# A change to a kernel

A Trainium2 kernel in raw Bass. Each change is traced through the code before it is run; then its result is given, and at the end why.

## The inputs

From the reference program:

~~~python
D_MODEL = 1024
BATCH = 1
SEQ = 512
DEPTH = 2
DEC_BATCH = 8
DEC_SEQ = 8
PAST_LEN = 4096
PAGE_SIZE = 128
H_RET = 4
DK_RET = D_MODEL // 8
DV_RET = D_MODEL // 4
D_RET_QK = H_RET * DK_RET
D_RET_V = H_RET * DV_RET
RET_CHUNK = 128
ROPE_BASE = 10000.0
D_LRU = D_MODEL
N_LRU_BLOCKS = 8
LRU_BLOCK = D_LRU // N_LRU_BLOCKS
CONV_W = 4
RG_C = 8.0
D_FF = 4 * D_MODEL
NORM_EPS = 1e-6
GN_EPS = 1e-5
D_IN = 2 * D_RET_QK + 2 * D_RET_V + 2 * D_LRU + 2 * D_MODEL
kernel_name = 'hybrid_retention_rglru_adaln_step'
_drawn_inputs = setup_inputs
def setup_inputs(seed: int = 0) -> dict:
    key = jax.random.key(seed)
    ks = jax.random.split(key, 32)
    f32 = jnp.float32
    def nrm(k, shape, scale):
        return jax.random.normal(k, shape, f32) * scale
    u = jax.random.uniform(ks[20], (DEPTH, D_LRU), f32, 0.9, 0.999)
    a0 = u ** (1.0 / RG_C)
    lru_lambda = jnp.log(a0) - jnp.log1p(-a0)
    return {
        'x_prompt': nrm(ks[0], (BATCH, SEQ, D_MODEL), 1.0),
        'x_sample': nrm(ks[1], (DEC_BATCH, DEC_SEQ, D_MODEL), 1.0),
        'c_prompt': nrm(ks[2], (BATCH, D_MODEL), 1.0),
        'c_sample': nrm(ks[3], (DEC_BATCH, D_MODEL), 1.0),
        'state_ret': nrm(ks[4], (DEPTH, DEC_BATCH, H_RET, DK_RET, DV_RET), 0.5),
        'state_lru': nrm(ks[5], (DEPTH, DEC_BATCH, D_LRU), 0.5),
        'state_conv': nrm(ks[6], (DEPTH, DEC_BATCH, CONV_W - 1, D_LRU), 1.0),
        'w_ada': nrm(ks[7], (DEPTH, D_MODEL, 6 * D_MODEL), 0.5 * D_MODEL ** -0.5),
        'b_ada': nrm(ks[8], (DEPTH, 6 * D_MODEL), 0.01),
        'norm1_g': 1.0 + nrm(ks[9], (DEPTH, D_MODEL), 0.02),
        'norm2_g': 1.0 + nrm(ks[10], (DEPTH, D_MODEL), 0.02),
        'w_in': nrm(ks[11], (DEPTH, D_MODEL, D_IN), D_MODEL ** -0.5),
        'w_proj_ret': nrm(ks[12], (DEPTH, D_RET_V, D_MODEL), D_RET_V ** -0.5),
        'w_proj_lru': nrm(ks[13], (DEPTH, D_LRU, D_MODEL), D_LRU ** -0.5),
        'w_out': nrm(ks[14], (DEPTH, D_MODEL, D_MODEL), D_MODEL ** -0.5),
        'conv_w': nrm(ks[15], (DEPTH, CONV_W, D_LRU), CONV_W ** -0.5),
        'conv_b': nrm(ks[16], (DEPTH, D_LRU), 0.01),
        'w_rg_a': nrm(ks[17], (DEPTH, N_LRU_BLOCKS, LRU_BLOCK, LRU_BLOCK), LRU_BLOCK ** -0.5),
        'b_rg_a': nrm(ks[18], (DEPTH, D_LRU), 0.01),
        'w_rg_x': nrm(ks[19], (DEPTH, N_LRU_BLOCKS, LRU_BLOCK, LRU_BLOCK), LRU_BLOCK ** -0.5),
        'b_rg_x': nrm(ks[21], (DEPTH, D_LRU), 0.01),
        'lru_lambda': lru_lambda,
        'w_mlp1': nrm(ks[22], (DEPTH, D_MODEL, D_FF), D_MODEL ** -0.5),
        'w_mlp2': nrm(ks[23], (DEPTH, D_FF, D_MODEL), D_FF ** -0.5),
        'final_g': 1.0 + nrm(ks[24], (D_MODEL,), 0.02),
    }
def setup_inputs(seed=0):
    import zlib
    import numpy as np
    out = dict(_drawn_inputs(seed))
    spreads = {}
    factors = {'norm2_g': 4.523, 'b_rg_a': 38.392, 'b_rg_x': 8.0, 'final_g': 8.224}
    for name, (base, spread) in spreads.items():
        noise = np.random.default_rng([zlib.crc32(name.encode()), seed]).standard_normal(out[name].shape)
        drawn = base * np.exp(spread * noise) if base else spread * noise
        out[name] = __import__('jax').numpy.asarray(drawn.astype(out[name].dtype))
    for name, factor in factors.items():
        out[name] = (out[name] * factor).astype(out[name].dtype)
    return out
~~~

## The kernel

This version passes the check below. Parts that the changes do not touch are left out, as marked.

~~~python
from contextlib import ExitStack
import numpy as np
import concourse.bass as bass
from concourse import mybir
F32 = mybir.dt.float32
F32R = mybir.dt.float32r
ALU = mybir.AluOpType
ACT = mybir.ActivationFunctionType
DM, SEQ, DEPTH, DB, DS, PAST = 1024, 512, 2, 8, 8, 4096
HEADS, DK, DV, CHUNK = 4, 128, 256, 128
NORM_EPS, GN_EPS, DEC_W = 1e-6, 1e-5, 4
KT = DM // 128
HALF_P, HALF_S = SEQ // 2, DB * DS // 2
HALF = HALF_P + HALF_S
TOK = 2 * HALF
GROUPS = 1 + DB
ADA_COLS = 6 * DM
ADA_GROUPS = ADA_COLS // 512
ADA_FIRST = ADA_GROUPS * 5 // 6
NB_S = DB * DS
AT_Q, AT_K, AT_V = 0, 4, 8
AT_MA, AT_G, AT_XL, AT_GL, AT_RET, AT_MB, AT_LRU, AT_OUT = (16 + 8 * n for n in range(8))
AT_MLP = AT_OUT + 8
QUARTERS = 4
LAYER_TILES = AT_MLP + QUARTERS * 16
STREAM = DEPTH * LAYER_TILES + 4
# ... lines 27 to 33 left out
NCONST = _n
S_BADA, S_G1, S_G2, S_CW, S_CB, S_BA, S_BX, S_LAM, NSMALL = 0, 48, 56, 64, 96, 104, 112, 120, 128
class Chain:
    def __init__(self, eng, sem, base):
        self.eng, self.sem, self.base, self.n = eng, sem, base, 0
    def link(self, ins, carry=None):
        self.n += 1
        ins.then_inc(self.sem, 1)
        self.eng.wait_ge(self.sem, self.base + self.n)
        if carry is not None:
            carry(self.eng)
def one(buf, m):
    return buf[:, bass.ds(m, 1), :].rearrange("p o (a b) -> p (o a) b", a=2)
def prompt(tile):
    return tile[:, :, 0:HALF_P]
def sample(tile):
    return tile[:, :, HALF_P:HALF]
def build(nc, stream, ada_in, x_in, c_in, small_in, fg_in, h0_in, conv_in, wrg_in, state_in, const_in,
          y_out, ret_p_out, lru_out, conv_out, ret_s_out):
    ctx = ExitStack()
    with ctx:
        at = [(nc.sbuf_base + 31) // 32 * 32]
        def place(name, shape, dt=F32, offset=None):
            size = int(np.prod(shape[1:])) * 4
            if offset is None:
                offset = at[0]
                at[0] += (size + 31) // 32 * 32
                assert at[0] <= nc.sbuf_usable_end, (name, at[0])
            t = nc.alloc_sbuf_tensor_at(name, shape, dt, offset=offset)
            offs[name] = offset
            return t
        offs = {}
        raw = place("raw", [128, 4, 1024])
        weight_h = place("weight_h", [128, 2, 1024], F32R)
        weight_l = place("weight_l", [128, 2, 1024], F32R)
        x = place("x", [128, KT, TOK])
# ... lines 70 to 119 left out
        def cst(name, rows=128):
            a, b = _off[name]
            return const[0:rows, a:b]
# ... lines 123 to 130 left out
        acc = [ctx.enter_context(nc.psum_tensor(f"acc{n}", [128, 2, 512], F32)) for n in range(2)]
        misc = ctx.enter_context(nc.psum_tensor("misc", [128, 4, 512], F32))
        def sem(name):
            return ctx.enter_context(nc.semaphore(name))
        raw_loaded = [sem(f"raw_loaded{n}") for n in range(4)]
        h_split, l_split, tile_done, acc_free = sem("h_split"), sem("l_split"), sem("tile_done"), sem("acc_free")
        small_loaded, const_loaded = sem("small_loaded"), sem("const_loaded")
        params_loaded, setup_act, setup_dve = sem("params_loaded"), sem("setup_act"), sem("setup_dve")
        c_loaded = sem("c_loaded")
        ada_loaded = [sem(f"ada_loaded{n}") for n in range(4)]
        ada_used, ada_copied = sem("ada_used"), sem("ada_copied")
        ada_turned, ada_out_ready, ada_ready, scales_ready = sem("ada_turned"), sem("ada_out_ready"), sem("ada_ready"), sem("scales_ready")
        squares_ready, square_chain, mean_ready, std_ready = sem("squares_ready"), sem("square_chain"), sem("mean_ready"), sem("std_ready")
        rstd_ready, xn_ready, xn_chain, h_rounded, h_ready = sem("rstd_ready"), sem("xn_ready"), sem("xn_chain"), sem("h_rounded"), sem("h_ready")
        qk_ready, v_turned, v_ready = sem("qk_ready"), sem("v_turned"), sem("v_ready")
        ma_ready = sem("ma_ready")
        stage_ready, scores_ready, masked_ready = sem("stage_ready"), sem("scores_ready"), sem("masked_ready")
        o_ready, s_ready, mv_ready, gstd_ready, norm_chain = sem("o_ready"), sem("s_ready"), sem("mv_ready"), sem("gstd_ready"), sem("norm_chain")
        on_ready, on_turned, o_t_ready, ret_p_stored = sem("on_ready"), sem("on_turned"), sem("o_t_ready"), sem("ret_p_stored")
        state_loaded, state_stored = [sem(f"state_loaded{n}") for n in range(2)], [sem(f"state_stored{n}") for n in range(2)]
        s_stage_ready, s_scores_ready, s_masked_ready = sem("s_stage_ready"), sem("s_scores_ready"), sem("s_masked_ready")
        s_o_ready, s_update_ready, s_state_ready = sem("s_o_ready"), sem("s_update_ready"), sem("s_state_ready")
        s_mv_ready, s_gstd_ready, s_chain, s_on_ready = sem("s_mv_ready"), sem("s_gstd_ready"), sem("s_chain"), sem("s_on_ready")
        s_turned, s_o_t_ready = sem("s_turned"), sem("s_o_t_ready")
        g_sig, g_silu, g_gated, g_rounded, o_split = sem("g_sig"), sem("g_silu"), sem("g_gated"), sem("g_rounded"), sem("o_split")
        ret_mixed = sem("ret_mixed")
        conv_chain, conv_kept = sem("conv_chain"), sem("conv_kept")
        wrg_loaded = [sem(f"wrg_loaded{n}") for n in range(2)]
        gates_ready, gates_read, r_ready, a_ready, e_ready, e_root = sem("gates_ready"), sem("gates_read"), sem("r_ready"), sem("a_ready"), sem("e_ready"), sem("e_root")
        lru_chain, cube_chain, cube_ready, gelu_tanh, gelu_ready = (
            sem("lru_chain"), sem("cube_chain"), sem("cube_ready"), sem("gelu_tanh"), sem("gelu_ready"))
        lru_u_ready, scans_done, y_ready, y_rounded = sem("lru_u_ready"), sem("scans_done"), sem("y_ready"), sem("y_rounded")
        mb_sig, mb_chain, m_ready, m_rounded, m_split = sem("mb_sig"), sem("mb_chain"), sem("m_ready"), sem("m_rounded"), sem("m_split")
        gate_chain, x_mixed, x_mlp = sem("gate_chain"), sem("x_mixed"), sem("x_mlp")
        relu_ready, u_ready, u_rounded, u_split = sem("relu_ready"), sem("u_ready"), sem("u_rounded"), sem("u_split")
        y_done, stored, waited = sem("y_done"), sem("stored"), sem("waited")
        first_squares = sem("first_squares")
        def carry(eng):
            eng.sem_inc(waited, 1)
        start_at_1 = {
            "dve": (x_mlp, x_mixed, qk_ready, conv_kept, lru_u_ready, scans_done, y_ready, gelu_ready, s_ready),
            "act": (v_ready, o_t_ready, s_o_t_ready, gates_read, state_stored[0], state_stored[1], ret_p_stored),
            "pe": (o_ready, s_o_ready),
            "pool": (o_split,),
        }
        block = ctx.enter_context(nc.Block())
        @block.sync
        def _(sp):
            def load(t, slot):
                sp.dma_start(raw[:, slot, :], stream[bass.ds(t, 1)].rearrange("o p n -> (o p) n")).then_inc(raw_loaded[slot], 16)
            def load_range(lay, first, count):
                with sp.Fori(0, count // 4) as i:
                    for j in range(4):
                        sp.wait_ge(l_split, lay * LAYER_TILES + i * 4 + (first + j + 1))
                        load(lay * LAYER_TILES + i * 4 + (first + j + 4), j)
            def load_ada(lay, first, groups, left, count):
                def load_tile(t, slot):
                    sp.wait_ge(ada_used, t + 1)
                    sp.dma_start(ada_raw[slot][:], ada_in[bass.ds(t, 1)].rearrange("o p n -> (o p) n")).then_inc(ada_loaded[slot], 16)
                for j in range(4):
                    if j == 3:
                        sp.wait_ge(left, count)
                        carry(sp)
                    load_tile(lay * (ADA_GROUPS * 4) + (first * 4 + j), j)
                with sp.Fori(0, groups - 1) as i:
                    for j in range(4):
                        load_tile(lay * (ADA_GROUPS * 4) + i * 4 + (first * 4 + j + 4), j)
            with sp.Fori(0, DEPTH) as lay:
                load_ada(lay, 0, ADA_FIRST, x_mlp, lay * 32 + 1)
                load_range(lay, 0, AT_MLP)
                load_ada(lay, ADA_FIRST, ADA_GROUPS - ADA_FIRST, tile_done, lay * LAYER_TILES + AT_MLP)
                load_range(lay, AT_MLP, LAYER_TILES - AT_MLP)
        @block.scalar
        def _(act):
            A = nc.scalar.activation
            for one_more in start_at_1["act"]:
                act.sem_inc(one_more, 1)
            act.dma_start(tmp[:, 0, 0:KT * GROUPS], c_in).then_inc(c_loaded, 16)
            act.dma_start(small[:], small_in).then_inc(small_loaded, 16)
            for t in range(2):
                act.dma_start(raw[:, t, :], stream[t]).then_inc(raw_loaded[t], 16)
            act.dma_start(const[:], const_in).then_inc(const_loaded, 16)
            for dst, src in [(x[:], x_in), (fg[:], fg_in), (h0[:], h0_in), (conv0[:], conv_in)]:
                act.dma_start(dst, src).then_inc(params_loaded, 16)
            for t in range(2, 4):
                act.dma_start(raw[:, t, :], stream[t]).then_inc(raw_loaded[t], 16)
            act.wait_ge(c_loaded, 16)
            c_raw, c_sig, c_silu = (tmp[:, n, 0:KT * GROUPS] for n in range(3))
            A(c_sig, c_raw, ACT.Sigmoid).then_inc(setup_act, 1)
            act.wait_ge(small_loaded, 16)
            lam = small[:, :, S_LAM:S_LAM + KT]
            e_abs, e_neg = tmp[:, 3, 0:16].rearrange("p (l k) -> p l k", l=2), tmp[:, 4, 0:16]
            A(e_abs, lam, ACT.Abs).then_inc(setup_act, 1)
            act.wait_ge(setup_act, 2)
            A(e_neg, tmp[:, 3, 0:16], ACT.Exp, scale=-1.0).then_inc(setup_act, 1)
            for t in range(2):
                act.dma_start(wrg[:, t, :], wrg_in[t]).then_inc(wrg_loaded[t], 16)
            for t in range(2):
                act.wait_ge(raw_loaded[t], 16)
                A(weight_h[:, t, :], raw[:, t, :], ACT.Copy).then_inc(h_split, 1)
            def split_h(lay, off, i, j):
                act.wait_ge(tile_done, lay * LAYER_TILES + i * 4 + (off + j + 1))
                act.wait_ge(raw_loaded[(j + 2) % 4], lay * (LAYER_TILES * 4) + i * 16 + 16 * (off // 4 + (j + 2) // 4 + 1))
                A(weight_h[:, j % 2, :], raw[:, (j + 2) % 4, :], ACT.Copy).then_inc(h_split, 1)
            def copied(lay, off, i, j):
                act.wait_ge(acc_free, lay * LAYER_TILES + i * 4 + (off + j + 3))
            def plain(lay, off, iters):
                with act.Fori(0, iters) as i:
                    for j in range(4):
                        split_h(lay, off, i, j)
            def ada_row_out(n, g):
                act.wait_ge(ada_used, n * 4 + 8)
                A(ada_row[0:GROUPS, :], misc[0:GROUPS, 2 + g, :], ACT.Copy).then_inc(ada_copied, 1)
            def ada_sum_out(n, g):
                act.wait_ge(ada_turned, n + 1)
                act.wait_ge(ada_ready, n + 1)
                A(ada_sum[:, g], misc[:, 2 + g, 0:384].rearrange("p (q c) -> p q c", q=4)[:, :, 0:GROUPS], ACT.Copy).then_inc(ada_out_ready, 1)
            def ada_groups(lay, first, groups):
                with act.Fori(0, groups // 2) as i:
                    for g in range(2):
                        n = lay * ADA_GROUPS + i * 2 + (first + g)
                        ada_row_out(n, g)
                        ada_sum_out(n, g)
            def norm_std(lay, which):
                act.wait_ge(mean_ready, lay * 2 + which + 1)
                A(qk[:, 2, :].rearrange("p (a b) -> p a b", a=2), misc[:, 0:2, 0:HALF], ACT.Sqrt, bias=eps_n[:]).then_inc(std_ready, 1)
            def norm_tile(lay, which, m, scale, shift_at):
                act.wait_ge(xn_ready, lay * 16 + (which * KT + 1) + m)
                sc = scale[:, bass.ds(m, 1), 0:1].rearrange("p o a -> p (o a)")
                sh = ada[:, bass.ds(m + shift_at, 1), 0:1].rearrange("p o a -> p (o a)")
                A(prompt(one(mix, m)), prompt(one(tmp, m)), ACT.Identity, bias=sh, scale=sc)
                A(prompt(one(h_hi, m)), prompt(one(tmp, m)), ACT.Identity, bias=sh, scale=sc)
                A(sample(one(h_hi, m)), sample(one(mix, m)), ACT.Copy).then_inc(h_rounded, 1)
            with act.Fori(0, DEPTH) as lay:
                ada_groups(lay, 0, 4)
                norm_std(lay, 0)
                with act.Fori(0, 2) as i:
                    for g in range(2):
                        for j in range(2):
                            norm_tile(lay, 0, i * 4 + (g * 2 + j), scale1, 0)
                        ada_row_out(lay * ADA_GROUPS + i * 2 + (4 + g), g)
                        ada_sum_out(lay * ADA_GROUPS + i * 2 + (4 + g), g)
                ada_groups(lay, 8, ADA_FIRST - 8)
                for j in range(4):
                    split_h(lay, AT_Q, 0, j)
                for j in range(4):
                    split_h(lay, AT_K, 0, j)
                with act.Fori(0, 2) as i:
                    for j in range(4):
                        split_h(lay, AT_V, i, j)
                        n, m = lay * 8 + i * 4 + j, i * 4 + j
                        act.wait_ge(v_turned, n + 1)
                        A(v_tok[:, :, bass.ds(m * 128, 128)], misc[:, 0, :].rearrange("p (c d) -> p c d", c=4), ACT.Copy)
                        A(v_s[0:NB_S, bass.ds(m * 128, 128)], misc[0:NB_S, 1, 0:128], ACT.Copy).then_inc(v_ready, 1)
                def o_evac(i, c, n):
                    act.wait_ge(on_turned, n + 1)
                    dst = o_t[:, bass.ds(i * 4, 4), (c // 2) * HALF + (c % 2) * CHUNK:(c // 2) * HALF + (c % 2) * CHUNK + CHUNK]
                    A(dst, misc[:, 3, :].rearrange("p (c d) -> p c d", c=4), ACT.Copy).then_inc(o_t_ready, 1)
                with act.Fori(0, 2) as i:
                    for c in range(4):
                        n = lay * 8 + i * 4 + c
                        if c:
                            o_evac(i, c - 1, lay * 8 + i * 4 + (c - 1))
                        split_h(lay, AT_MA, i, c)
                        copied(lay, AT_MA, i, c)
                        A(one(mix, i * 4 + c), one(mix, i * 4 + c), ACT.Sigmoid).then_inc(ma_ready, 1)
                        act.wait_ge(mv_ready, n + 1)
                        A(gstd[:], mv[:, :, 1], ACT.Sqrt, bias=eps_g[:]).then_inc(gstd_ready, 1)
                    o_evac(i, 3, n)
                    act.wait_ge(s_ready, n + 1 + 1)
                    act.dma_start(ret_p_out[bass.ds(lay * 4 + i * 2, 2)].rearrange("h p n -> p h n"), s_p[:]).then_inc(ret_p_stored, 16)
                act.wait_ge(ret_p_stored, lay * 32 + 32 + 1)
                def load_state(i, e):
                    act.wait_ge(state_stored[e], lay * 32 + i * 16 + 1)
                    act.dma_start(s_s[:, e], state_in[bass.ds(lay, 1), :, bass.ds(i * 2 + e, 1)].rearrange("l b h p n -> p (l b h) n")).then_inc(state_loaded[e], 16)
                with act.Fori(0, 2) as i:
                    for j in range(4):
# ... lines 308 to 316 left out
                        else:
                            act.wait_ge(s_turned, n + 1)
                            for half in range(2):
                                last = A(sample(one(o_t, i * 4 + (2 * e + half))), misc[:, 1, 256 + 64 * half:320 + 64 * half].rearrange("p (a b) -> p a b", a=2), ACT.Copy)
                            last.then_inc(s_o_t_ready, 1)
                            act.wait_ge(s_state_ready, n * 4 + 4)
# ... lines 323 to 325 left out
                with act.Fori(0, 2) as i:
                    for j in range(4):
                        n, m = lay * 8 + i * 4 + j, i * 4 + j
                        split_h(lay, AT_XL, i, j)
                        act.wait_ge(g_gated, n + 1)
                        A(one(b_hi, m), one(tmp, m), ACT.Copy).then_inc(g_rounded, 1)
                def lru_gates(m, slot):
                    lm = lay * 8 + m
# ... lines 334 to 346 left out
                def gelu(i, j):
                    act.wait_ge(cube_ready, lay * 8 + i * 4 + (j + 1))
                    A(side[:, j % 2, 0:TOK], side[:, j % 2, 0:TOK], ACT.Tanh, scale=0.7978845608028654).then_inc(gelu_tanh, 1)
# ... lines 350 to 365 left out
                with act.Fori(0, 2) as i:
                    for j in range(4):
# ... lines 368 to 370 left out
                        A(one(tmp, m), acc[j % 2][:, :, 0:HALF], ACT.Sigmoid).then_inc(mb_sig, 1)
                        A(one(b_hi, m), one(qk, m), ACT.Copy).then_inc(y_rounded, 1)
                plain(lay, AT_LRU, 1)
                zero = lay * 0
# ... lines 375 to 377 left out
                for m in range(KT):
                    act.wait_ge(m_ready, lay * 8 + m + 1)
                    A(one(b_hi, zero + m), one(mix, zero + m), ACT.Copy).then_inc(m_rounded, 1)
                split_h(lay, AT_LRU + 4, zero, 3)
                plain(lay, AT_OUT, 2)
                n = lay * ADA_GROUPS + ADA_FIRST
                ada_row_out(n, 0)
                norm_std(lay, 1)
                ada_sum_out(n, 0)
                for m in range(KT):
                    norm_tile(lay, 1, m, scale2, 3 * KT)
                    if m == 2:
                        ada_row_out(n + 1, 1)
                    if m == 4:
                        ada_sum_out(n + 1, 1)
                with act.Fori(0, QUARTERS) as qt:
                    with act.Fori(0, 2) as i:
                        for j in range(4):
                            n, m = lay * 32 + qt * 8 + i * 4 + j, i * 4 + j
                            split_h(lay, AT_MLP, qt * 4 + i, j)
                            act.wait_ge(u_ready, n + 1)
                            A(one(b_hi, m), tmp[:, 2 + j % 2, :].rearrange("p (a b) -> p a b", a=2), ACT.Copy).then_inc(u_rounded, 1)
                    with act.Fori(0, 2) as i:
                        for j in range(4):
                            split_h(lay, AT_MLP + 8, qt * 4 + i, j)
            act.wait_ge(mean_ready, 2 * DEPTH + 1)
            A(qk[:, 2, :].rearrange("p (a b) -> p a b", a=2), misc[:, 0:2, 0:HALF], ACT.Sqrt, bias=eps_n[:]).then_inc(std_ready, 1)
            act.wait_ge(y_ready, DEPTH * 8 + 1)
            act.wait_ge(conv_kept, DEPTH * 8 + 1)
            act.dma_start(lru_out, lru_c[:]).then_inc(stored, 16)
            act.dma_start(conv_out, conv_c[:]).then_inc(stored, 16)
            act.wait_ge(y_done, KT)
            act.dma_start(y_out, tmp[:]).then_inc(stored, 16)
            act.wait_ge(stored, 48)
            for j in range(2):
                act.wait_ge(wrg_loaded[j], 16 * (DEPTH * KT // 2 + 1))
            for j in range(4):
                act.wait_ge(raw_loaded[j], 16 * (STREAM // 4))
        @block.vector
        def _(dve):
            V = nc.vector
            dve.sem_inc(acc_free, 2)
            for one_more in start_at_1["dve"]:
                dve.sem_inc(one_more, 1)
            V.memset(eps_n[:], NORM_EPS)
            V.memset(eps_g[:], GN_EPS)
            dve.wait_ge(setup_act, 1)
            V.tensor_tensor(c_act[:], tmp[:, 0, 0:KT * GROUPS], tmp[:, 1, 0:KT * GROUPS], ALU.mult).then_inc(setup_dve, 1)
            V.memset(q_sm[:], 0.0)
            V.memset(p_ms[:], 0.0)
            dve.wait_ge(setup_act, 3)
            lam = small[:, :, S_LAM:S_LAM + KT]
            e, d, s, s2, p, rl = (tmp[:, 4, 16 * n:16 * n + 16] for n in range(6))
            ch = Chain(dve, setup_dve, 1)
            ch.link(V.tensor_scalar(d, e, 2.0, None, ALU.add))
            ch.link(V.reciprocal(p, d))
            ch.link(V.tensor_tensor(s, e, p, ALU.mult))
            ch.link(V.tensor_tensor(s2, s, s, ALU.mult))
            ch.link(V.tensor_scalar(p, s2, 1.0 / 15, None, ALU.mult))
            for k in (13, 11, 9, 7, 5, 3):
                ch.link(V.scalar_tensor_tensor(p, p, 1.0 / k, s2, ALU.add, ALU.mult))
            ch.link(V.scalar_tensor_tensor(p, p, 1.0, s, ALU.add, ALU.mult))
            ch.link(V.tensor_scalar(rl.rearrange("p (l k) -> p l k", l=2), lam, -1.0, 0.0, ALU.mult, ALU.max))
            ch.link(V.scalar_tensor_tensor(s, p, 2.0, rl, ALU.mult, ALU.add))
            V.tensor_scalar(sp_pos[:], s, 8.0, None, ALU.mult)
            V.tensor_scalar(sp_neg[:], s, -8.0, None, ALU.mult)
            V.tensor_scalar(half_ba[:].rearrange("p (l k) -> p l k", l=2), small[:, :, S_BA:S_BA + KT], 0.5, None, ALU.mult)
            ch.link(V.tensor_scalar(half_bx[:].rearrange("p (l k) -> p l k", l=2), small[:, :, S_BX:S_BX + KT], 0.5, None, ALU.mult))
            dve.wait_ge(params_loaded, 16 * 4)
            dve.wait_ge(const_loaded, 16)
            V.memset(qk[:, 0, :], 0.0).then_inc(setup_dve, 1)
            with dve.Fori(0, KT) as m:
                row = x[:, bass.ds(m, 1), :].rearrange("p o n -> p (o n)")
                V.tensor_tensor(qk[:, 1, :], row, row, ALU.mult).then_inc(first_squares, 1)
                dve.wait_ge(first_squares, m * 2 + 1)
                V.tensor_tensor(qk[:, 0, :], qk[:, 0, :], qk[:, 1, :], ALU.add).then_inc(first_squares, 1)
                dve.wait_ge(first_squares, m * 2 + 2)
            dve.sem_inc(squares_ready, 1)
            for t in range(2):
                dve.wait_ge(h_split, t + 1)
                V.tensor_tensor(weight_l[:, t, :], raw[:, t, :], weight_h[:, t, :].bitcast(F32), ALU.subtract).then_inc(l_split, 1)
            def split_l(lay, off, i, j):
                dve.wait_ge(h_split, lay * LAYER_TILES + i * 4 + (off + j + 3))
                V.tensor_tensor(weight_l[:, j % 2, :], raw[:, (j + 2) % 4, :], weight_h[:, j % 2, :].bitcast(F32), ALU.subtract).then_inc(l_split, 1)
            def done(lay, off, i, j):
                dve.wait_ge(tile_done, lay * LAYER_TILES + i * 4 + (off + j + 1))
            def copied(lay, off, i, j):
                dve.wait_ge(acc_free, lay * LAYER_TILES + i * 4 + (off + j + 3))
            def norm(lay, which, scale, shift_at):
                n = lay * 2 + which
                std, rstd = qk[:, 2, :], qk[:, 3, :]
                rv = rstd.rearrange("p (a b) -> p a b", a=2)
                dve.wait_ge(std_ready, n + 1)
                V.reciprocal(rstd, std).then_inc(rstd_ready, 1)
                dve.wait_ge(rstd_ready, n + 1)
                carry(dve)
                def normed(m, base):
                    ch = Chain(dve, xn_chain, base)
                    ch.link(V.tensor_tensor(one(tmp, m), one(x, m), rv, ALU.mult))
                    xs = one(tmp, m)[:, :, HALF_P:HALF].rearrange("p a (b t) -> p a b t", t=DS)
                    hs = one(mix, m)[:, :, HALF_P:HALF].rearrange("p a (b t) -> p a b t", t=DS)
                    sc = scale[:, bass.ds(m, 1), 1:GROUPS].rearrange("p o (a b) -> p (o a) b", a=2).unsqueeze(3).to_broadcast([128, 2, 4, DS])
                    sh = ada[:, bass.ds(m + shift_at, 1), 1:GROUPS].rearrange("p o (a b) -> p (o a) b", a=2).unsqueeze(3).to_broadcast([128, 2, 4, DS])
                    ch.link(V.tensor_tensor(xs, xs, sc, ALU.mult))
                    V.tensor_tensor(hs, xs, sh, ALU.add).then_inc(xn_ready, 1)
                with dve.Fori(0, KT) as m:
                    normed(m, n * 16 + m * 2)
            with dve.Fori(0, DEPTH) as lay:
                dve.wait_ge(x_mlp, lay * 32 + 1)
                carry(dve)
                def gains(scale, seg, g_at):
                    gb = small[:, bass.ds(lay, 1), g_at:g_at + KT].rearrange("p o k -> p (o k)").unsqueeze(2).to_broadcast([128, KT, GROUPS])
                    V.scalar_tensor_tensor(scale[:], ada[:, seg * KT:(seg + 1) * KT, :], 1.0, gb, ALU.add, ALU.mult).then_inc(scales_ready, 1)
                dve.wait_ge(ada_ready, lay * ADA_GROUPS + 4 + 2)
                gains(scale1, 1, S_G1)
                dve.wait_ge(scales_ready, lay * 2 + 1)
                norm(lay, 0, scale1, 0)
                for off, factor in ((AT_Q, 1.0), (AT_K, DK ** -0.5)):
                    for j in range(4):
                        split_l(lay, off, 0, j)
                        done(lay, off, 0, j)
                        a = acc[j % 2][:, :, 0:HALF]
                        c0 = 4 * (j % 2)
                        t1, t2 = (o_t[:, c0 + q, :].rearrange("p (a b) -> p a b", a=2) for q in range(2))
                        dve.wait_ge(qk_ready, lay * 8 + max(off - AT_Q + j - 1, 0) + 1)
                        V.scalar_tensor_tensor(t1, a, factor, cos, ALU.mult, ALU.mult)
                        V.scalar_tensor_tensor(t2[0:64], a[64:128], factor, sin[64:128], ALU.mult, ALU.mult)
                        V.scalar_tensor_tensor(t2[64:128], a[0:64], factor, sin[0:64], ALU.mult, ALU.mult).then_inc(acc_free, 1)
                        copied(lay, off, 0, j)
                        V.tensor_tensor(qk[:, off - AT_Q + j, :], o_t[:, c0, :], o_t[:, c0 + 1, :], ALU.add).then_inc(qk_ready, 1)
                with dve.Fori(0, 2) as i:
                    for j in range(4):
                        done(lay, AT_V, i, j)
                        dst = o_t[:, 2 + j % 2, :]
                        V.tensor_copy(dst[:, 0:SEQ].rearrange("p (a b) -> p a b", a=2), prompt(acc[j % 2]))
                        V.tensor_copy(dst[:, SEQ:TOK].rearrange("p (a b) -> p a b", a=2), sample(acc[j % 2])).then_inc(acc_free, 1)
                        split_l(lay, AT_V, i, j)
                with dve.Fori(0, 2) as i:
                    dve.wait_ge(ret_p_stored, lay * 32 + i * 16 + 1)
                    V.memset(s_p[:], 0.0)
                    for c in range(4):
                        n = lay * 8 + i * 4 + c
                        dve.wait_ge(scores_ready, n + 1)
                        for e in range(2):
                            h = i * 2 + e
                            V.tensor_tensor(p_m[:, e, :], misc[:, 0, e * 256:e * 256 + 128], mask[:, bass.ds(h, 1), :].rearrange("p o t -> p (o t)"), ALU.mult)
                            last = V.tensor_scalar(kd_p[:, e, :], misc[:, 0, e * 256 + 128:e * 256 + 256], kdec[:, bass.ds(h, 1)], None, ALU.mult)
                        last.then_inc(masked_ready, 1)
                        done(lay, AT_MA, i, c)
                        V.tensor_copy(one(mix, i * 4 + c), acc[c % 2][:, :, 0:HALF]).then_inc(acc_free, 1)
                        split_l(lay, AT_MA, i, c)
                        dve.wait_ge(o_ready, n + 1 + 1)
# ... lines 530 to 600 left out
                def lru_first(m, slot):
                    n = lay * 8 + m
                    t0, t1, t2, t3 = (tmp[:, q, :] for q in (4, 5 + slot, 6 - slot, 7))
                    t1v = t1.rearrange("p (a b) -> p a b", a=2)
                    dve.wait_ge(gates_read, n + 1 + 1)
                    V.tensor_scalar(t0, t0, 0.5, 0.5, ALU.mult, ALU.add).then_inc(r_ready, 1)
                    V.scalar_tensor_tensor(t1v, t1v, 1.0, one(qk, m), ALU.add, ALU.mult)
                    dve.wait_ge(a_ready, n + 1)
                    Chain(dve, lru_chain, n * 5).link(V.tensor_tensor(t0, t3, t3, ALU.mult))
                    V.scalar_tensor_tensor(t0, t0, 1.0, t2, ALU.add, ALU.mult).then_inc(e_ready, 1)
# ... lines 611 to 634 left out
                def gelu(i, j):
                    n = lay * 8 + i * 4 + j
                    dve.wait_ge(gelu_tanh, n + 1)
                    V.scalar_tensor_tensor(tmp[:, j, :], side[:, j % 2, 0:TOK], 1.0, tmp[:, j, :], ALU.add, ALU.mult).then_inc(gelu_ready, 1)
# ... lines 639 to 673 left out
                def merge(i, j):
                    m = i * 4 + j
                    done(lay, AT_LRU, i, j)
                    V.tensor_tensor(one(tmp, m), acc[j % 2][:, :, 0:HALF], one(tmp, m), ALU.mult).then_inc(acc_free, 1)
                    copied(lay, AT_LRU, i, j)
                    V.tensor_tensor(one(mix, m), one(mix, m), one(tmp, m), ALU.add).then_inc(m_ready, 1)
                def split_merged(m):
                    dve.wait_ge(m_rounded, lay * 8 + m + 1)
                    V.tensor_tensor(one(b_lo, zero + m), one(mix, zero + m), one(b_hi, zero + m).bitcast(F32), ALU.subtract).then_inc(m_split, 1)
# ... lines 683 to 694 left out
                def gated_add(j, m, gate_at, base, signal, left):
                    dve.wait_ge(signal, left + 1)
                    a = acc[j % 2][:, :, 0:HALF]
                    gate = ada[:, bass.ds(m + gate_at, 1), 0:1].rearrange("p o q -> p (o q)")
                    gs = ada[:, bass.ds(m + gate_at, 1), 1:GROUPS].rearrange("p o (a b) -> p (o a) b", a=2).unsqueeze(3).to_broadcast([128, 2, 4, DS])
                    V.scalar_tensor_tensor(prompt(one(x, m)), prompt(a), gate, prompt(one(x, m)), ALU.mult, ALU.add)
                    ts = tmp[:, 4 + j % 2, 0:64]
                    V.tensor_tensor(ts.rearrange("p (a b t) -> p a b t", a=2, t=DS), sample(a).rearrange("p a (b t) -> p a b t", t=DS), gs, ALU.mult).then_inc(acc_free, 1)
                    base()
                    xs = sample(one(x, m))
                    V.tensor_tensor(xs, xs, ts.rearrange("p (a b) -> p a b", a=2), ALU.add).then_inc(signal, 1)
                with dve.Fori(0, 2) as i:
                    for j in range(4):
                        done(lay, AT_OUT, i, j)
                        gated_add(j, i * 4 + j, 2 * KT, lambda: copied(lay, AT_OUT, i, j), x_mixed, lay * 8 + i * 4 + max(j - 1, 0))
                        split_l(lay, AT_OUT, i, j)
                dve.wait_ge(ada_ready, lay * ADA_GROUPS + ADA_FIRST + 2)
                gains(scale2, 4, S_G2)
                dve.wait_ge(scales_ready, lay * 2 + 2)
                norm(lay, 1, scale2, 3 * KT)
                with dve.Fori(0, QUARTERS) as qt:
                    with dve.Fori(0, 2) as i:
                        for j in range(4):
                            n, m = lay * 32 + qt * 8 + i * 4 + j, i * 4 + j
                            done(lay, AT_MLP, qt * 4 + i, j)
                            V.tensor_scalar(tmp[:, j % 2, :].rearrange("p (a b) -> p a b", a=2), acc[j % 2][:, :, 0:HALF], 0.0, None, ALU.max).then_inc(acc_free, 1)
                            split_l(lay, AT_MLP, qt * 4 + i, j)
                            dve.wait_ge(u_rounded, n + 1)
                            V.tensor_tensor(one(b_lo, m), tmp[:, 2 + j % 2, :].rearrange("p (a b) -> p a b", a=2), one(b_hi, m).bitcast(F32), ALU.subtract).then_inc(u_split, 1)
                    dve.wait_ge(squares_ready, lay * 5 + qt + 2)
                    carry(dve)
                    with dve.Fori(0, 2) as i:
                        for j in range(4):
                            done(lay, AT_MLP + 8, qt * 4 + i, j)
                            dve.wait_ge(ada_ready, lay * ADA_GROUPS + ADA_GROUPS + 2)
                            gated_add(j, i * 4 + j, 5 * KT, lambda: copied(lay, AT_MLP + 8, qt * 4 + i, j), x_mlp,
                                      lay * 32 + qt * 8 + i * 4 + max(j - 1, 0))
                            split_l(lay, AT_MLP + 8, qt * 4 + i, j)
            dve.wait_ge(std_ready, 2 * DEPTH + 1)
            V.reciprocal(qk[:, 3, :], qk[:, 2, :]).then_inc(rstd_ready, 1)
            dve.wait_ge(rstd_ready, 2 * DEPTH + 1)
            with dve.Fori(0, KT) as m:
                flat = lambda b: b[:, bass.ds(m, 1), :].rearrange("p o n -> p (o n)")
                V.scalar_tensor_tensor(flat(tmp), flat(x), fg[:, bass.ds(m, 1)], qk[:, 3, :], ALU.mult, ALU.mult).then_inc(y_done, 1)
        @block.gpsimd
        def _(pool):
            G = nc.gpsimd
            def sum_squares(wait, chain):
                with pool.Fori(0, KT) as m:
                    wait(m)
                    flat = x[:, bass.ds(m, 1), :].rearrange("p o n -> p (o n)")
                    G.tensor_tensor(qk[:, 1, :], flat, flat, ALU.mult).then_inc(square_chain, 1)
                    pool.wait_ge(square_chain, chain + m * 2 + 1)
                    G.tensor_tensor(qk[:, 0, :], qk[:, 0, :], qk[:, 1, :], ALU.add).then_inc(square_chain, 1)
                    pool.wait_ge(square_chain, chain + m * 2 + 2)
                pool.sem_inc(squares_ready, 1)
            def add_bias(n, at_q, g):
                pool.wait_ge(ada_out_ready, n + 1)
                bias = small[:, bass.ds(lay, 1), bass.ds(at_q, 4)].rearrange("p o q -> p (o q)").unsqueeze(2).to_broadcast([128, 4, GROUPS])
                G.tensor_tensor(ada[:, bass.ds(at_q, 4), :], ada_sum[:, g], bias, ALU.add).then_inc(ada_ready, 1)
            def add_biases(first, groups):
                with pool.Fori(0, groups // 2) as i:
                    for g in range(2):
                        add_bias(lay * ADA_GROUPS + i * 2 + (first + g), i * 8 + (first + g) * 4, g)
            def lower(which, m):
                pool.wait_ge(h_rounded, lay * 16 + (which * KT + 1) + m)
                carry(pool)
                G.tensor_tensor(one(h_lo, m), one(mix, m), one(h_hi, m).bitcast(F32), ALU.subtract).then_inc(h_ready, 1)
            pool.sem_inc(ada_ready, 2)
            for one_more in start_at_1["pool"]:
                pool.sem_inc(one_more, 1)
            pool.wait_ge(params_loaded, 16 * 4)
            pool.wait_ge(small_loaded, 16)
            pool.wait_ge(const_loaded, 16)
            with pool.Fori(0, DEPTH) as lay:
                add_biases(0, 4)
                with pool.Fori(0, 2) as i:
                    for g in range(2):
                        for j in range(2):
                            lower(0, i * 4 + (g * 2 + j))
                        add_bias(lay * ADA_GROUPS + i * 2 + (4 + g), i * 8 + (4 + g) * 4, g)
                add_biases(8, ADA_FIRST - 8)
                with pool.Fori(0, 2) as i:
                    for c in range(4):
                        n = lay * 8 + i * 4 + c
                        pool.wait_ge(qk_ready, lay * 8 + 8 + 1)
                        pool.wait_ge(o_ready, lay * 8 + i * 4 + max(c - 1, 0) + 1)
                        cols = slice((c // 2) * HALF + (c % 2) * CHUNK, (c // 2) * HALF + (c % 2) * CHUNK + CHUNK)
                        for e in range(2):
                            h = i * 2 + e
                            G.tensor_copy(k_st[:, c % 2, e, :], qk[:, bass.ds(h + 4, 1), cols].rearrange("p o t -> p (o t)"))
                            last = G.tensor_tensor(q_st[:, c % 2, e, :], qk[:, bass.ds(h, 1), cols].rearrange("p o t -> p (o t)"),
                                                   qdec[:, bass.ds(h, 1), 0:CHUNK].rearrange("p o t -> p (o t)"), ALU.mult)
                        last.then_inc(stage_ready, 1)
                with pool.Fori(0, 4) as h:
                    n = lay * 4 + h
                    pool.wait_ge(s_o_ready, n + 1)
                    G.tensor_copy(k_ss[:].rearrange("p (a b) -> p a b", a=2), sample(one(qk, h + 4)))
                    dst = q_sm[:].rearrange("p (a b s) -> p a b s", a=2, s=72)[:, :, :, 0:DS]
                    src = sample(one(qk, h)).rearrange("p a (b t) -> p a b t", t=DS)
                    for a in range(2):
                        dec = qdec[:, bass.ds(h, 1), CHUNK:CHUNK + DS].to_broadcast([128, 4, DS])
                        last = G.tensor_tensor(dst[:, a], src[:, a], dec, ALU.mult)
                    last.then_inc(s_stage_ready, 1)
                with pool.Fori(0, KT) as m:
                    n = lay * 8 + m
                    pool.wait_ge(s_o_t_ready, lay * 4 + 4 + 1)
                    pool.wait_ge(acc_free, lay * LAYER_TILES + (AT_XL + 2))
                    G.tensor_tensor(one(tmp, m), one(tmp, m), one(o_t, m), ALU.mult).then_inc(g_gated, 1)
                    pool.wait_ge(g_rounded, n + 1)
                    carry(pool)
                    G.tensor_tensor(one(b_lo, m), one(tmp, m), one(b_hi, m).bitcast(F32), ALU.subtract).then_inc(o_split, 1)
                with pool.Fori(0, 2) as i:
                    for j in range(4):
                        n = lay * 8 + i * 4 + j
                        arg, g = side[:, j % 2, 0:TOK], tmp[:, j, :]
                        pool.wait_ge(acc_free, lay * LAYER_TILES + i * 4 + (AT_GL + j + 3))
                        pool.wait_ge(gelu_ready, lay * 8 + i * 4 + max(j - 1, 0) + 1)
                        pool.wait_ge(conv_kept, lay * 8 + 8 + 1)
                        G.tensor_tensor(arg, g, g, ALU.mult).then_inc(cube_chain, 1)
                        pool.wait_ge(cube_chain, n * 2 + 1)
                        carry(pool)
                        G.tensor_scalar(arg, arg, 0.044715, 1.0, ALU.mult, ALU.add).then_inc(cube_chain, 1)
                        pool.wait_ge(cube_chain, n * 2 + 2)
                        G.tensor_tensor(arg, arg, g, ALU.mult).then_inc(cube_ready, 1)
                base = lay * (5 * 17)
                pool.wait_ge(acc_free, lay * LAYER_TILES + (AT_LRU + 2))
                carry(pool)
                G.memset(qk[:, 0, :], 0.0).then_inc(square_chain, 1)
                pool.wait_ge(square_chain, base + 1)
                carry(pool)
                sum_squares(lambda m: pool.wait_ge(x_mixed, lay * 8 + m + 1 + 1), base + 1)
                n_ada = lay * ADA_GROUPS + ADA_FIRST
                zero = lay * 0
                add_bias(n_ada, zero + ADA_FIRST * 4, 0)
                for m in range(KT):
                    lower(1, zero + m)
                    if m == 4:
                        add_bias(n_ada + 1, zero + (ADA_FIRST + 1) * 4, 1)
                with pool.Fori(0, QUARTERS) as qt:
                    with pool.Fori(0, 4) as i:
                        for j in range(2):
                            n = lay * 32 + qt * 8 + i * 2 + j
                            pool.wait_ge(acc_free, lay * LAYER_TILES + qt * 16 + i * 2 + (AT_MLP + j + 3))
                            G.tensor_tensor(tmp[:, 2 + j, :], tmp[:, j, :], tmp[:, j, :], ALU.mult).then_inc(u_ready, 1)
                    qbase = base + 17 + qt * 17
                    pool.wait_ge(mean_ready, lay * 2 + 2)
# ... lines 842 to 847 left out
        def _(pe):
            M = nc.tensor.matmul
            pe.sem_inc(ada_used, 4)
            for one_more in start_at_1["pe"]:
                pe.sem_inc(one_more, 1)
            def stream_tile(lay, off, i, j, rhs_hi, rhs_lo, ready=None):
                pe.wait_ge(l_split, lay * LAYER_TILES + i * 4 + (off + j + 1))
                pe.wait_ge(acc_free, lay * LAYER_TILES + i * 4 + (off + j + 1))
                for k in range(KT):
                    if ready is not None:
                        ready(k)
                    wh = weight_h[:, j % 2, k * 128:(k + 1) * 128]
                    wl = weight_l[:, j % 2, k * 128:(k + 1) * 128]
                    for n, (w, r) in enumerate(((wh, rhs_hi), (wh, rhs_lo), (wl, rhs_hi))):
                        for half in range(2):
                            last = M(acc[j % 2][:, half, 0:HALF], w, r[:, k, half * HALF:(half + 1) * HALF], start=(k == 0 and n == 0), stop=(k == KT - 1 and n == 2))
                last.then_inc(tile_done, 1)
            def plain(lay, off, rhs_hi, rhs_lo, ready=None):
                with pe.Fori(0, 2) as i:
                    for j in range(4):
                        stream_tile(lay, off, i, j, rhs_hi, rhs_lo, ready if j == 0 else None)
            def mean_square(n):
                pe.wait_ge(squares_ready, n)
                for half in range(2):
                    last = M(misc[:, half, 0:HALF], mean_w, qk[:, 0, half * HALF:(half + 1) * HALF], start=True, stop=True)
                last.then_inc(mean_ready, 1)
            pe.wait_ge(setup_dve, 1)
            with pe.Fori(0, DEPTH) as lay:
                def ada_group(n, g, between=None):
                    pe.wait_ge(ada_ready, n + 1)
                    for j in range(4):
                        pe.wait_ge(ada_loaded[j], n * 16 + 16)
                        for kk in range(2):
                            k = 2 * j + kk
                            last = M(misc[0:GROUPS, 2 + g, :], c_act[:, k * GROUPS:(k + 1) * GROUPS], ada_raw[j][:, kk * 512:(kk + 1) * 512], start=(k == 0), stop=(k == KT - 1))
                        last.then_inc(ada_used, 1)
                        if j == 0 and between is not None:
                            between()
                def ada_groups(first, groups):
                    with pe.Fori(0, groups // 2) as i:
                        n = lay * ADA_GROUPS + i * 2 + first
                        ada_group(n, 0)
                        ada_group(n + 1, 1, lambda: turn(n, 0))
                        turn(n + 1, 1)
                def turn(n, g):
                    pe.wait_ge(ada_copied, n + 1)
                    pe.wait_ge(const_loaded, 16)
                    for q in range(4):
                        last = M(misc[:, 2 + g, q * 96:(q + 1) * 96], ada_row[0:GROUPS, q * 128:(q + 1) * 128], ident[0:GROUPS, 0:96], start=True, stop=True)
                    last.then_inc(ada_turned, 1)
# ... lines 898 to 904 left out
                def turn_v(n, j):
                    pe.wait_ge(acc_free, n[0] + (j + 3))
                    pe.wait_ge(v_ready, n[1] + j + 1)
                    src = o_t[:, 2 + j % 2, :]
                    for c in range(4):
                        nc.tensor.transpose(misc[:, 0, c * 128:(c + 1) * 128], src[:, c * 128:(c + 1) * 128], ident)
                    nc.tensor.transpose(misc[0:NB_S, 1, 0:128], src[:, SEQ:TOK], ident).then_inc(v_turned, 1)
# ... lines 912 to 918 left out
                def turn_o(n):
                    pe.wait_ge(on_ready, n + 1)
                    pe.wait_ge(o_t_ready, n + 1)
                    for e in range(2):
                        for half in range(2):
                            last = nc.tensor.transpose(misc[:, 3, (2 * e + half) * 128:(2 * e + half + 1) * 128], on_p[:, e, half * 128:(half + 1) * 128], ident)
                    last.then_inc(on_turned, 1)
# ... lines 926 to 948 left out
                def sample_scores(n, h):
                    pe.wait_ge(s_stage_ready, n + 1)
                    pe.wait_ge(o_t_ready, lay * 8 + 8 + 1)
                    M(misc[0:NB_S, 0, 0:NB_S], k_ss[:], sample(one(qk, h)), start=True, stop=True)
                    nc.tensor.transpose(misc[0:NB_S, 0, 128:256], k_ss[:], ident).then_inc(s_scores_ready, 1)
                def sample_o(n, v):
                    pe.wait_ge(s_masked_ready, n * 2 + 1)
                    pe.wait_ge(s_o_t_ready, n + 1)
                    carry(pe)
                    o = misc[:, 1, 0:DV]
                    M(o, p_ms[0:NB_S, :], v, start=True, stop=False)
                    for b in range(DB):
                        last = M(o, q_sm[:, b * 64:b * 64 + 128], s_s[:, e, b, :], start=False, stop=(b == DB - 1))
                    last.then_inc(s_o_ready, 1)
                def sample_updates(n, pairs, v):
                    for pair in pairs:
                        if pair > 1:
                            pe.wait_ge(s_state_ready, n * 4 + (pair - 1))
                            carry(pe)
                        for b in range(2):
                            last = M(misc[:, 2 + pair % 2, b * 256:(b + 1) * 256], kd_s[0:NB_S, 2 * (pair % 2) + b, :], v, start=True, stop=True)
                        last.then_inc(s_update_ready, 1)
# ... lines 971 to 992 left out
                def gates(m, slot, turn):
                    n = lay * 8 + m
                    if turn == 1:
                        pe.wait_ge(conv_kept, n + 1 + 1)
                    pe.wait_ge(wrg_loaded[slot], lay * 64 + i * 16 + 16 * turn)
                    pe.wait_ge(gates_read, n + 1)
                    for gate in range(2):
                        for half in range(2):
                            rhs = qk[:, bass.ds(m, 1), half * HALF:(half + 1) * HALF].rearrange("p o t -> p (o t)")
                            last = M(misc[:, 2 * gate + half, 0:HALF], wrg[:, slot, gate * 128:(gate + 1) * 128], rhs, start=True, stop=True)
                    last.then_inc(gates_ready, 1)
# ... lines 1004 to 1033 left out
def constants():
    t = np.zeros((128, NCONST), np.float32)
    def put(name, value):
        a, b = _off[name]
        value = np.asarray(value, np.float32)
        t[:value.shape[0], a:b] = value.reshape(value.shape[0], -1)
# ... lines 1040 to 1042 left out
    pos_s = np.tile(np.float32(PAST) + np.arange(DS, dtype=np.float32), DB).reshape(2, HALF_S)
# ... lines 1044 to 1066 left out
def tiles(w):
    return w.reshape(KT, 128, -1, 128).transpose(2, 1, 0, 3).reshape(-1, 128, 1024)
def ada_tiles(w):
    return w.reshape(4, 2, 128, ADA_GROUPS, 512).transpose(3, 0, 2, 1, 4).reshape(-1, 128, 1024)
def per_feature(a):
    a = np.moveaxis(a, -1, 0)
    return np.ascontiguousarray(np.moveaxis(a.reshape((KT, 128) + a.shape[1:]), 0, 1))
def kernel(**inputs):
# ... lines 1075 to 1087 left out
    w_ada = np.concatenate([ada_tiles(a["w_ada"][l]) for l in range(DEPTH)])
    stream = np.concatenate(w)
    xp = per_feature(a["x_prompt"][0]).reshape(128, KT, 2, HALF_P)
    xs = per_feature(a["x_sample"].reshape(NB_S, DM)).reshape(128, KT, 2, HALF_S)
# ... lines 1092 to 1095 left out
    arrays = {
        "stream": stream,
        "ada_in": w_ada,
        "x_in": np.ascontiguousarray(np.concatenate([xp, xs], axis=3).reshape(128, KT, TOK)),
# ... lines 1100 to 1113 left out
    ins = [nc.dram_tensor(n, v.shape, F32, kind="ExternalInput").ap() for n, v in arrays.items()]
    outs_ap = [nc.dram_tensor(n, s, F32, kind="ExternalOutput").ap() for n, s in outs.items()]
# ... lines 1116 to 1125 left out
~~~

## The check

Each version is built for the chip and then run in the instruction-level simulator with its race detector on. The run must end, and the outputs must be finite and agree with the reference within bounds. A version can fail by a data race, a semaphore race, a deadlock, NaN or inf, wrong values, a read of memory that it has not written, or a refusal by the build. The simulator fills memory that was never written with NaN and refuses most reads of bytes that still belong to an earlier tile. The race detector takes semaphore waits and drains, with what follows from them, as order. Queue order serves between TensorE's matmuls and transposes, except in the row-tile case below; on another engine it does not order a compute instruction's write after an earlier compute instruction's read, whatever the distance. It also counts as data races, when nothing orders them, two engines on one PSUM bank and 32-partition quadrant, reads included; two matmuls from different row tiles of one tiling mode into one bank and quadrant; and two Pool instructions in which different Q7 cores both read or both write the same 16 partitions, the cores being counted from each operand's start partition. A wait on an engine's compute instruction covers its earlier compute instructions. Most reads of SBUF or PSUM bytes last written under another tensor's name are refused, padding included.

## Change 1, to the kernel above

~~~diff
--- before.py
+++ after.py
@@ -207,13 +207,9 @@
                 act.sem_inc(one_more, 1)
             act.dma_start(tmp[:, 0, 0:KT * GROUPS], c_in).then_inc(c_loaded, 16)
             act.dma_start(small[:], small_in).then_inc(small_loaded, 16)
-            for t in range(2):
-                act.dma_start(raw[:, t, :], stream[t]).then_inc(raw_loaded[t], 16)
             act.dma_start(const[:], const_in).then_inc(const_loaded, 16)
             for dst, src in [(x[:], x_in), (fg[:], fg_in), (h0[:], h0_in), (conv0[:], conv_in)]:
                 act.dma_start(dst, src).then_inc(params_loaded, 16)
-            for t in range(2, 4):
-                act.dma_start(raw[:, t, :], stream[t]).then_inc(raw_loaded[t], 16)
             act.wait_ge(c_loaded, 16)
             c_raw, c_sig, c_silu = (tmp[:, n, 0:KT * GROUPS] for n in range(3))
             A(c_sig, c_raw, ACT.Sigmoid).then_inc(setup_act, 1)
@@ -225,9 +221,6 @@
             A(e_neg, tmp[:, 3, 0:16], ACT.Exp, scale=-1.0).then_inc(setup_act, 1)
             for t in range(2):
                 act.dma_start(wrg[:, t, :], wrg_in[t]).then_inc(wrg_loaded[t], 16)
-            for t in range(2):
-                act.wait_ge(raw_loaded[t], 16)
-                A(weight_h[:, t, :], raw[:, t, :], ACT.Copy).then_inc(h_split, 1)
             def split_h(lay, off, i, j):
                 act.wait_ge(tile_done, lay * LAYER_TILES + i * 4 + (off + j + 1))
                 act.wait_ge(raw_loaded[(j + 2) % 4], lay * (LAYER_TILES * 4) + i * 16 + 16 * (off // 4 + (j + 2) // 4 + 1))
@@ -454,6 +447,8 @@
                 dve.wait_ge(first_squares, m * 2 + 2)
             dve.sem_inc(squares_ready, 1)
             for t in range(2):
+                dve.wait_ge(raw_loaded[t], 16)
+                V.tensor_copy(weight_h[:, t, :], raw[:, t, :]).then_inc(h_split, 1)
                 dve.wait_ge(h_split, t + 1)
                 V.tensor_tensor(weight_l[:, t, :], raw[:, t, :], weight_h[:, t, :].bitcast(F32), ALU.subtract).then_inc(l_split, 1)
             def split_l(lay, off, i, j):
@@ -766,6 +761,9 @@
             pool.wait_ge(params_loaded, 16 * 4)
             pool.wait_ge(small_loaded, 16)
             pool.wait_ge(const_loaded, 16)
+            for t in range(4):
+                pool.wait_ge(ada_used, 4 * t + 8)
+                pool.dma_start(raw[:, t, :], stream[t]).then_inc(raw_loaded[t], 16)
             with pool.Fori(0, DEPTH) as lay:
                 add_biases(0, 4)
                 with pool.Fori(0, 2) as i:
~~~

### Trace

1. The diff, in order.
 - Scalar: the four `raw[:, t, :]` loads for t = 0..3, each `then_inc(raw_loaded[t], 16)`, leave the ACT queue.
 - Scalar: the two ACT copies raw -> `weight_h[:, t, :]`, their `raw_loaded[t]` waits and the two `h_split` increments leave.
 - Vector: before each setup subtraction come `dve.wait_ge(raw_loaded[t], 16)` and `V.tensor_copy(weight_h[:, t, :], raw[:, t, :]).then_inc(h_split, 1)`.
 - Pool: after the three setup waits and before `pool.Fori(0, DEPTH)`, four rounds of `pool.wait_ge(ada_used, 4 * t + 8)` followed by a DMA into `raw[:, t, :]` adding 16 to `raw_loaded[t]`.

2. Vector hunk, operands. `raw` is F32 [128, 4, 1024] and `weight_h` is F32R [128, 2, 1024], both in SBUF. The copy is 1024 elements to 1024 elements, on the engine that already writes the F32R `weight_l`. The following `dve.wait_ge(h_split, t + 1)` sees 1, then 2, so the same-engine read of `weight_h` is behind its writer's semaphore. That wait closes this hazard.

3. Vector hunk, counts. `h_split` still reaches 2 in setup, so the `+3` in `split_l` keeps its base. The next ACT writer of `weight_h` is `split_h`, behind `tile_done` >= 1. The first tile needs `l_split` >= 1 on PE, and that increment follows the DVE copy. Slot 0 is therefore ordered; slot 1 follows likewise through `tile_done` >= 2.

4. Removed ACT waits. They ordered the ACT copies behind the loads. The next ACT reader of `raw` is `split_h`, which has its own `raw_loaded[(j + 2) % 4]` wait; for AT_Q, j = 0 this is slot 2 at 16. The total in `raw_loaded` is unchanged, since each slot still gets one initial increment of 16.

5. Pool hunk, thresholds: t = 0 needs `ada_used` >= 8, t = 1 needs 12, t = 2 needs 16, t = 3 needs 20. PE opens with `pe.sem_inc(ada_used, 4)`, and each `ada_group` adds four through `last.then_inc(ada_used, 1)` over j = 0..3. After groups 0, 1, 2 and 3 the values are 8, 12, 16 and 20. So Pool needs one, two, three and four complete groups. Can PE reach all four while Pool stands here?

6. PE's own gate is `pe.wait_ge(ada_ready, n + 1)` at the head of `ada_group`. Pool has already run `pool.sem_inc(ada_ready, 2)`.
 - Group 0 waits for 1: passes. SP's tiles 0..3 wait for `ada_used` >= 1..4 and, at j = 3, `x_mlp` >= 1, which DVE's start increment gives. `ada_used` becomes 8.
 - Group 1 waits for 2: passes. Tiles 4..7 wait for 5..8, all satisfied. The `between` call `turn(0, 0)` needs `ada_copied` >= 1, which ACT's `ada_row_out(0, 0)` gives after `ada_used` >= 8. `ada_used` becomes 12.
 - Group 2 waits for `ada_ready` >= 3.

7. Who supplies the third `ada_ready`? The printed increment is in `add_bias`: `G.tensor_tensor(ada[...], ada_sum[:, g], bias, ALU.add).then_inc(ada_ready, 1)`. Its first call is `add_biases(0, 4)` inside `pool.Fori(0, DEPTH)`, which stands after the new loop in Pool's program. ACT supplies `ada_out_ready`, but only Pool turns that into `ada_ready`.

8. Pool by hand: t = 0 passes at 8 and loads slot 0; t = 1 passes at 12 and loads slot 1; t = 2 waits for 16. PE is at group 2 with `ada_used` = 12, waiting for `ada_ready` = 3 while it holds 2. Pool cannot reach `add_bias(0, 0, 0)`, and PE cannot reach group 2's first matmul. Each waits on the other, whatever the DMA timing.

9. Could something else lift either count? Part of PE's layer body, lines 898 to 904, is left out, but a third group carries n = 2 and meets the same gate. ACT's `ada_row_out` threshold `n * 4 + 8` agrees that 16 means three groups. DVE waits for `ada_ready` >= 6 before `gains`, and SP waits for `ada_used` >= 9 for tile 8, which 12 allows; neither supplies the missing increment.

10. Remaining places before the stall: slots 0 and 1 are written once, each by a Pool DMA, and read by DVE behind the full 16, which the Trainium skill's DMA page gives as the point at which all data has landed. No reader of slots 2 or 3 is reached, so no earlier race or unwritten read comes from the change.

11. Weighing: the vector move is sound. The Pool waits for t = 2 and t = 3 sit in front of the `add_bias` calls that they indirectly need, and the cycle closes at t = 2 on every schedule. The run is expected to stop with Pool on `ada_used` >= 16 and PE on `ada_ready` >= 3.

Verdict before the run: it deadlocks (chance of passing: 2 in 100).

### Result

The version deadlocked.

~~~text
DeadlockException: Deadlock detected!
simulate(): machine quiescent with 6 timeline(s) still parked — deadlock:
  Core 0: PE waits for PL, PL waits for PE.
  The program has branches, so an instruction said to be still to come may never run.
  Core 0: PE is stuck at I-9396 (FusedRegOps, just before kernel.py:880): ada_ready (Sem122) is 2 and must be >= 3. PL I-4542 (TensorTensor, kernel.py:749) would add 1, but comes 11 instructions after I-4520, where PL is stuck; 7 more instructions would add to it.
  Core 0: PL is stuck at I-4520 (DMACopy, kernel.py:766): ada_used (Sem118) is 12 and must be >= 16. PE I-5308 (Matmult, kernel.py:880) adds 1 on each pass of its loop, and PE is stuck in that loop at I-9396; 23 more instructions would add to it.
  Core 0: SP is stuck at I-9004 (FusedRegOps, just before kernel.py:189): ada_used (Sem118) is 12 and must be >= 13. PE I-5308 (Matmult, kernel.py:880) adds 1 on each pass of its loop, and PE is stuck in that loop at I-9396; 23 more instructions would add to it.
  Core 0: ACT is stuck at I-423 (Activation, kernel.py:236): ada_used (Sem118) is 12 and must be >= 16. PE I-5308 (Matmult, kernel.py:880) adds 1 on each pass of its loop, and PE is stuck in that loop at I-9396; 23 more instructions would add to it.
  Core 0: DVE is stuck at I-9142 (FusedRegOps, just before kernel.py:485): ada_ready (Sem122) is 2 and must be >= 6. PL I-4542 (TensorTensor, kernel.py:749) would add 1, but comes 11 instructions after I-4520, where PL is stuck; 7 more instructions would add to it.
~~~

## Trying a fix

Steps 6 to 8 found it: PL stands at `ada_used` 12 of 16 and PE at `ada_ready` 2 of 3. The threshold `4 * t + 8` must stay within 12 for all four loads; `2 * t + 6` does so and keeps them staged.

~~~diff
--- before.py
+++ after.py
@@ -763,5 +763,5 @@
             pool.wait_ge(const_loaded, 16)
             for t in range(4):
-                pool.wait_ge(ada_used, 4 * t + 8)
+                pool.wait_ge(ada_used, 2 * t + 6)
                 pool.dma_start(raw[:, t, :], stream[t]).then_inc(raw_loaded[t], 16)
             with pool.Fori(0, DEPTH) as lay:
~~~

The waits become 6, 8, 10 and 12, and PE reaches 12 with `ada_ready` at 2, so Pool gets to `add_bias`. The counts of `raw_loaded`, `h_split` and `l_split` are unchanged. A new risk is `h_split`, now raised by two engines: ACT's first later increment follows `xn_ready`, which DVE gives after its setup waits. The F32R copy on Vector and the Pool DMA remain unproven by a run, a small doubt. Chance of passing: 90 in 100.

The patched version stopped with an error in the simulator.

~~~text
RuntimeError: Attempt to update semaphore #100 raw_loaded0 but it's being used by a software dma
~~~

### A second try, on top of the first

The first fault is probably gone: the deadlock no longer shows, and a second fault that it hid stops the run. The message names `raw_loaded0`, in use by a software DMA when something else updates it. The change's Pool line, `pool.dma_start(raw[:, t, :], stream[t]).then_inc(raw_loaded[t], 16)`, makes Pool's software DMA an owner of that semaphore. After `l_split` >= 1, SP's `load` adds 16 to the same `raw_loaded[0]` from a hardware queue. All four slots share this slip. This repair gives Pool's loads a semaphore that no other engine updates, and must still supply the first 16 in each `raw_loaded[t]`, since the thresholds of `split_h` and ACT's last waits count them. Pool therefore waits for its own load, then adds 16 with `sem_inc`, so the loads stay on Pool.

~~~diff
--- before.py
+++ after.py
@@ -166,4 +166,5 @@
         y_done, stored, waited = sem("y_done"), sem("stored"), sem("waited")
         first_squares = sem("first_squares")
+        raw_staged = sem("raw_staged")
         def carry(eng):
             eng.sem_inc(waited, 1)
@@ -764,5 +765,7 @@
             for t in range(4):
                 pool.wait_ge(ada_used, 2 * t + 6)
-                pool.dma_start(raw[:, t, :], stream[t]).then_inc(raw_loaded[t], 16)
+                pool.dma_start(raw[:, t, :], stream[t]).then_inc(raw_staged, 16)
+                pool.wait_ge(raw_staged, 16 * t + 16)
+                pool.sem_inc(raw_loaded[t], 16)
             with pool.Fori(0, DEPTH) as lay:
                 add_biases(0, 4)
~~~

Only Pool's loads raise `raw_staged`, one in flight at a time, so 16, 32, 48 and 64 are exact. `sem_inc` after each wait carries the landed data to DVE and ACT, and every `raw_loaded` total stays as before. `state_stored` already mixes an engine's `sem_inc` with ACT's DMAs. The risks are the one added semaphore, an increment of 16 by `sem_inc`, and later faults that the error hid; they look small. Chance of passing: 88 in 100.

The patched version passed the check.

The pass confirms that the thresholds 6 to 12 break the cycle and that `raw_staged` removes the refusal; the patched version was not run on a chip. The patch cures both faults. It gives up the later gating of all four slots (8, 12, 16 and 20 became 6, 8, 10 and 12) and the overlap of the four loads, and `add_bias` now waits for them to land. "`state_stored` already mixes" rests on left-out lines for its stores; the printed `ret_p_stored` shows such a mix.

## Why change 1 failed

Two rules decide the case. An engine's program stands at an unmet semaphore wait, so a wait must not precede its engine's own increment that the awaited producer needs; this comes from the code. Before the change ACT issued the loads with no wait on `ada_used`. By the same counts a chip would hang too (not run there); the Trainium skill's page on debugging hangs names an unsatisfiable set of semaphore waits as a usual cause.

The hidden second fault has its own rule: the simulator refused an update of a semaphore that a software DMA was using. The message does not name the updater; SP's `load` is the only other one in the printed lines. The skill's DMA page advises dedicating a semaphore to DMA and puts loads issued from GpSimd on the software path, those from SP and ACT on the hardware path. Before the change `raw_loaded` was raised by ACT and SP loads alone in the printed lines, so the two kinds never met. No chip run shows what the mixing would do there. In the patch `raw_loaded[t]` still takes Pool's `sem_inc` beside SP's hardware loads; the simulator accepts this, though the advice to dedicate a semaphore would avoid it.

The trace in hindsight. The forecast of a deadlock was right, and steps 5 to 8 decided it and hold. Step 9 left open the omitted part of PE's layer body (lines 898 to 904) and closed it by the gate for n = 2; the message settles that doubt. The trace checked the total of `raw_loaded` in step 4 but did not ask which kind of DMA raises it; the first try's forecast named the Pool DMA as unproven without finding the shared semaphore. The patched version keeps the vector-side copy and passes, which supports steps 2 to 4 in the simulator.

To carry over. When loads move to another engine behind a progress semaphore, compute the highest count the producer can reach before that engine's own later increments are needed, and compare every new threshold with it. If the move turns them into software DMAs, also check that nothing else raises their completion semaphore.
